# A change to a kernel

A Trainium2 kernel in raw Bass. Each change is traced through the code before it is run; then its result is given, and at the end why.

## The inputs

From the reference program:

~~~python
D_MODEL = 1024
BATCH = 1
SEQ = 256
DEPTH = 1
DEC_BATCH = 8
DEC_SEQ = 1
PAST_LEN = 2048
PAGE_SIZE = 128
N_MEM = 256
SB_HEADS = 8
SB_HEAD_DIM = 64
SB_WIDTH = SB_HEADS * SB_HEAD_DIM
SB_BLOCK = 128
SB_SCALE = SB_HEAD_DIM ** -0.5
SB_BIAS_INIT = -6.0
MEM_HEADS = 4
MEM_HEAD_DIM = 128
MEM_WIDTH = MEM_HEADS * MEM_HEAD_DIM
MEM_SCALE = MEM_HEAD_DIM ** -0.5
RW_HEADS = 8
RW_HEAD_DIM = 64
RW_WIDTH = RW_HEADS * RW_HEAD_DIM
DECAY_LORA = 64
AAA_LORA = 64
GATE_LORA = 128
RW_SPLITS = (RW_WIDTH, RW_WIDTH, RW_WIDTH, DECAY_LORA, AAA_LORA, GATE_LORA)
RW_SHIFT_WIDTH = sum(RW_SPLITS)
RW_GN_EPS = 64e-5
N_EXPERTS = 32
TOP_K = 4
D_FF = D_MODEL
SWIGLU_ALPHA = 1.702
SWIGLU_LIMIT = 7.0
MOE_BLOCK = 128
DN_ALPHA = (2 * DEPTH) ** 0.25
DN_BETA = (8 * DEPTH) ** -0.25
LN_EPS = 1e-5
IN_SPLITS = (SB_WIDTH, SB_WIDTH, SB_WIDTH, MEM_WIDTH, RW_SHIFT_WIDTH, D_MODEL, D_MODEL, D_MODEL)
IN_WIDTH = sum(IN_SPLITS)
kernel_name = 'stickbreak_rwkv7_memxattn_moe_deepnorm_step'
~~~

The reference program's inputs, by name, type and shape:

~~~text
x_prompt: float32 [1, 256, 1024]
x_sample: float32 [8, 1, 1024]
cache_sb_k: float32 [1, 160, 128, 8, 64]
cache_sb_v: float32 [1, 160, 128, 8, 64]
cache_mem_k: float32 [1, 8, 256, 4, 128]
cache_mem_v: float32 [1, 8, 256, 4, 128]
state_rw_shift: float32 [1, 8, 1792]
state_rw_wkv: float32 [1, 8, 8, 64, 64]
page_table: int32 [8, 16]
mem_prompt: float32 [1, 256, 1024]
w_in: float32 [1, 1024, 6912]
sb_bias: float32 [1, 8]
mu_rw: float32 [1, 1792]
w_decay0: float32 [1, 512]
w_decay2: float32 [1, 64, 512]
w_aaa0: float32 [1, 512]
w_aaa2: float32 [1, 64, 512]
w_gate2: float32 [1, 128, 512]
rw_k_k: float32 [1, 512]
rw_k_a: float32 [1, 512]
rw_r_k: float32 [1, 8, 64]
rw_gn_g: float32 [1, 512]
rw_gn_b: float32 [1, 512]
w_mem_kv: float32 [1, 1024, 1024]
w_sb_o: float32 [1, 512, 1024]
w_mem_o: float32 [1, 512, 1024]
w_rw_o: float32 [1, 512, 1024]
w_out: float32 [1, 1024, 1024]
ln1_g: float32 [1, 1024]
ln1_b: float32 [1, 1024]
w_router: float32 [1, 1024, 32]
b_router: float32 [1, 32]
w_gate_up: float32 [1, 32, 1024, 2048]
b_gate_up: float32 [1, 32, 2048]
w_down: float32 [1, 32, 1024, 1024]
b_down: float32 [1, 32, 1024]
ln2_g: float32 [1, 1024]
ln2_b: float32 [1, 1024]
~~~

## The kernel

This version passes the check below. Parts that the changes do not touch are left out, as marked.

~~~python
from contextlib import ExitStack
import numpy as np
import concourse.bass as bass
from concourse import mybir
F32 = mybir.dt.float32
I32 = mybir.dt.int32
ALU = mybir.AluOpType
ACT = mybir.ActivationFunctionType
AX = mybir.AxisListType
P = 128
D = 1024
KT = D // P
NP_TOK = 256
NB = 8
T = NP_TOK + NB
# ... lines 16 to 31 left out
C = 64
# ... lines 33 to 61 left out
    first, last = at_place(it, place)
# ... lines 63 to 68 left out
def psum_plan():
    g = []
    add = lambda name, bank: g.append((name, bank))
# ... lines 72 to 77 left out
            add("params", 0)
            add("shift_in", 1)
            add("later", 2)
        if c == 1:
            add(("qb", 0), 6)
        if c:
            add(("qb", c), 6 + c % 2)
        for ft in range(4 * c, min(4 * c + 4, FT)):
            add(("p", ft), ft % 6)
    add(("cs_s", 0), 5)
    for h in range(MH):
        add(("mk", h), h)
    for tt in range(2):
        add(("mv", tt), (4, 0)[tt])
    for tt in range(3):
        add(("kt", tt), tt)
        add(("vt", tt), 3 + tt)
    for tt in range(2):
        add(("mkt", tt), tt)
    for j in range(4):
        add(("shift_out", j), 2 + j)
    for g4 in range(4):
        for hp in range(2):
            add(("z", g4, hp), ((0, 1), (2, 4))[g4 % 2][hp])
    add(("cs_s", 1), 0)
    for g4 in range(4):
        for hp in range(2):
            add(("cs", g4, hp), ((2, 4), (1, 0))[g4 % 2][hp])
    add("so_s", 5)
    for g4 in range(4):
# ... lines 108 to 118 stand in the diff
    add(("mo", 3), 4)
    for h in range(MH):
        add(("mz", h), 1)
        add(("mpT", h), 2)
    for b in range(NB):
        add(("mqb", b), 0)
    add("mzT", 1)
    add("so_sT", 2)
    add("mpTs", 4)
    for i in range(2):
        add(("mpv", i), (0, 6)[i])
    add("mo_s", 4)
    add("mo_sT", 2)
    six = (0, 1, 2, 4, 5, 6)
    turn = 0
    for nm, n in (("st", 4), ("sa", 4), ("vb", 4),
                  ("so_out", 8), ("ys", 1)):
        for t in range(n):
            add((nm, t), six[turn % 6])
            turn += 1
    def grams(n):
        add(("tab",) + n, six[4])
        add(("tkv",) + n, six[5])
        for hp in range(2):
            add(("g1", hp) + n, six[2 + hp])
        for hp in range(2):
            add(("g2", hp) + n, six[4 + hp])
    grams(RW_PARTS[0])
    for it, n in enumerate(RW_PARTS):
        for hp in range(2):
# ... lines 149 to 191 left out
            self.where[name] = (bank, self.uses[bank])
            self.uses[bank] += 1
class Chain:
    def __init__(self, eng, sem):
        self.eng, self.sem, self.at, self.n = eng, sem, 0, 0
    def __call__(self, ins):
        ins.then_inc(self.sem, 1)
        self.at = self.at + 1
        self.n += 1
        self.eng.wait_ge(self.sem, self.at)
def build(nc, A, O):
    items = slot_items()
    G = Groups(psum_plan())
    ctx = ExitStack()
    with ctx:
        def sb(name, shape, dt=F32):
            return ctx.enter_context(nc.sbuf_tensor(name, shape, dt))
        sems = {}
        def sem(name):
            if name not in sems:
                sems[name] = ctx.enter_context(nc.semaphore(name))
            return sems[name]
        bank = [ctx.enter_context(nc.psum_tensor(f"bank{i}", [P, 512], F32)) for i in range(8)]
        full = [sem(f"bank{i}_full") for i in range(8)]
        free = [sem(f"bank{i}_free") for i in range(8)]
        landed = [sem(f"slot{i}_landed") for i in range(RING)]
        ring = sb("ring", [P, RING, SLOT])
        proj = sb("projT", [P, (FT + KT) * T])
        pT = proj[:, 0:FT * T].rearrange("p (f t) -> p f t", f=FT)
        xT = proj[:, FT * T:].rearrange("p (f t) -> p f t", f=KT)
        memT = sb("memT", [P, KT, T])
        mergedT = memT
        early = sb("early", [P, 4206])
# ... lines 225 to 230 stand in the diff
        psh = early[:, 4080:4206].rearrange("p (t b) -> p t b", b=9)
        ident = sb("ident", [P, P])
        ones = sb("ones", [P, P])
        tri_ge = sb("tri_ge", [P, P])
        tri_lt = sb("tri_lt", [P, P])
        blk = sb("blk", [P, P])
        blk64 = sb("blk64", [P, P])
        idd = sb("idd", [P, 64])
        id32 = sb("id32", [P, NE])
        iota = sb("iota", [P, CAP])
        eps = sb("eps", [P, 2])
        pcol = sb("param_cols", [P, 42 + 2 * KT])
        pick = sb("pick", [P, 15])
        pick4 = sb("pick4", [P, 12])
        sb_bias = sb("sb_bias_bc", [P, SBH])
        pages = sb("pages", [1, NB * PAGES], I32)
        flag = sb("overflow", [P, 1], I32)
        arena = sb("arena", [P, 19220])
        YB = 13070
        def ar(off, *dims):
            n = int(np.prod(dims))
            assert off + n <= 19220
            v = arena[:, off:off + n]
            if len(dims) == 2:
                return v.rearrange("p (a b) -> p a b", a=dims[0])
            if len(dims) == 3:
                return v.rearrange("p (a b c) -> p a b c", a=dims[0], b=dims[1])
            return v
        ktok, vtok = ar(YB, 3, W5), ar(YB + 1536, 3, W5)
        mktok, mvtok = ar(YB + 3072, 2, W5), ar(YB + 4096, 2, W5)
# ... lines 261 to 263 left out
        same = [None] + [ar(9500 + 128 * i, P) for i in range(5)] + [blk[:]]
# ... lines 265 to 276 left out
        LD, AA, KK, KM, GG, BON, T1, T2 = (ar(1056 * i, 4, T) for i in range(8))
# ... lines 278 to 282 left out
        Nt, Tm, Tt, Xm, AK, Tl = (ar(R0 + 5120 + 256 * i, 4, C) for i in range(6))
        Nm = [ar(R0 + 6656 + 512 * i, 4, C) for i in range(2)]
# ... lines 285 to 313 left out
        moe_slot = [ring[:, 0, :], ar(14624, SLOT), ring[:, 2, :], proj[:, 0:SLOT], proj[:, SLOT:2 * SLOT],
                    early[:, 0:SLOT], ring[:, 3, :], ring[:, 1, :]]
        halves = (slice(0, C), slice(C, P))
# ... lines 317 to 366 left out
        def take(eng, name):
            b, use = G.where[name]
            eng.wait_ge(full[b], use + 1)
            return bank[b]
        def gone(eng, name):
            b, use = G.where[name]
            eng.wait_ge(free[b], use + 1)
        def freed_by(name):
            return free[G.where[name][0]]
# ... lines 376 to 401 left out
        def _(sp):
# ... lines 403 to 496 left out
            for i, tt in enumerate(H1_ORDER):
                t0, rows = TOK[tt]
                dst = O["y_prompt"][0, t0:t0 + rows, :] if tt < 2 else O["y_sample"].rearrange("b s d -> (b s) d")
                for half in range(2):
                    c = slice(512 * half, 512 * half + 512)
# ... lines 502 to 505 left out
        def _(g):
# ... lines 507 to 512 left out
            link(g.affine_select(out=ident[:], in_=ident[:], compare_op=ALU.not_equal, fill=1.0, base=0,
                                 pattern=[[-1, P]], channel_multiplier=1))
# ... lines 515 to 520 left out
            sel = lambda m, src, op, base, pat, cm: link(g.affine_select(
                out=m, in_=src, compare_op=op, fill=0.0, base=base, pattern=pat, channel_multiplier=cm))
# ... lines 523 to 526 left out
            link(g.affine_select(out=paged(in_order), in_=paged(in_order), compare_op=ALU.not_equal, fill=1.0, base=0,
                                 pattern=[[-32, 4], [-1, 32]], channel_multiplier=1))
# ... lines 529 to 535 left out
                sel(v, v, ALU.is_ge, m - 1, [[m, P // m], [0, m]], -1)
            for i in range(6):
                lo = ident[:] if i == 0 else same[i]
                for h in halves:
                    ins = g.tensor_tensor(lev[i][h, :], same[i + 1][h, h], lo[h, h], ALU.subtract)
                ins.then_inc(sem("masks"), 1)
            for h in halves:
                link(g.tensor_tensor(m_up[h, :], tri_lt[h, h], blk[h, h], ALU.mult))
                link(g.tensor_tensor(m_upi[h, :], m_up[h, :], ident[h, h], ALU.add))
                link(g.tensor_tensor(m_lo[h, :], blk[h, h], m_upi[h, :], ALU.subtract))
            link(g.tensor_tensor(m_lo[:], m_lo[:], lev[0][:], ALU.mult))
            link(g.tensor_scalar(blk64[:], blk[:], 1.0 / 64, 0.0, ALU.mult, ALU.add))
            link(g.tensor_tensor(idd[:], ident[:, 0:64], ident[:, 64:128], ALU.add))
            link(g.tensor_tensor(id32[:], ident[:, 0:NE], ident[:, NE:2 * NE], ALU.add))
            for i in range(2, 4):
                link(g.tensor_tensor(id32[:], id32[:], ident[:, NE * i:NE * i + NE], ALU.add))
            link(g.iota(iota[:], pattern=[[1, CAP]], base=1, channel_multiplier=0, allow_small_or_imprecise_dtypes=True))
            link(g.memset(scanm[:], 1.0))
            link(g.memset(scanm[:].rearrange("p (c j) -> p c j", j=C)[:, :, 0:1], 0.0))
            link(g.memset(eps[:, 0:1], GN_EPS))
            link(g.memset(eps[:, 1:2], LN_EPS))
            link(g.memset(pick[:], 0.0))
            link(g.memset(pick[:, 7:8], 1.0))
            link(g.memset(pick4[:], 1.0))
            sel(pick4[:], pick4[:], ALU.is_ge, 128, [[-32, 12]], 1)
            sel(pick4[:], pick4[:], ALU.is_ge, 31 - 128, [[32, 12]], -1)
            def own_rows(m, step, offs, n):
                link(g.memset(m, 0.0))
                mv_ = m.rearrange("p (h d) -> p h d", h=n)
                for q in range(4):
                    link(g.affine_select(out=mv_, in_=mv_, compare_op=ALU.not_equal, fill=1.0, base=-step * q - offs,
# ... lines 567 to 572 stand in the diff
            own_rows(m_mem[0], 36, 0, MH)
            for u in range(16, 22):
                second_half(("K", u))
            own_rows(m_mem[1], 36, 16, MH)
            g.sem_inc(sem("masks"), 1)
            for u in range(22, 32):
                second_half(("K", u))
            for u in range(6):
                second_half(("V", u))
            def out(dst, src):
                g.dma_start(dst, src).then_inc(sem("out_done"), 16)
            n_out = 0
            for tt in range(3):
                gone(g, ("kt", tt))
                gone(g, ("vt", tt))
            for nm, src in (("sb_k", ktok), ("sb_v", vtok)):
                out(O[nm + "_prompt"][0, 0].rearrange("(t p) h d -> p t (h d)", p=P), src[:, 0:2, :])
                out(O[nm + "_sample"][0].rearrange("b s h d -> b (s h d)"), src[0:NB, 2, :])
            for tt in range(2):
                gone(g, ("mkt", tt))
                gone(g, ("mv", tt))
            for j in range(4):
                gone(g, ("shift_out", j))
            out(O["mem_k"][0, 0].rearrange("(t p) h d -> p t (h d)", p=P), mktok)
            out(O["mem_v"][0, 0].rearrange("(t p) h d -> p t (h d)", p=P), mvtok)
            out(O["shift_prompt"][0], shout[0:1, :])
            out(O["shift_sample"][0], shout[1:9, :])
            n_out += 8
            for u in range(6, 12):
                second_half(("V", u))
# ... lines 603 to 621 left out
            g.wait_ge(sem("kk_sq"), 1)
# ... lines 623 to 659 left out
            take(g, ("h1T", 1, 1))
# ... lines 661 to 672 left out
        def _(pe):
            opened = [0] * 8
            def start(name):
                b, use = G.where[name]
                assert opened[b] == use, name
                opened[b] += 1
                if use:
                    pe.wait_ge(free[b], use)
                return bank[b]
            def done(name, ins):
                ins.then_inc(full[G.where[name][0]], 1)
# ... lines 684 to 780 left out
            def branches(first, last):
                at = 0
                for name in beside():
                    kind, br, dt = name
                    n = KT if kind == "gate" else 4
                    lo, hi = max(first - at, 0), min(last - at, n)
                    at += n
                    if lo >= hi:
                        continue
                    b = start(name) if lo == 0 else bank[G.where[name][0]]
                    if kind == "gate":
                        arrived(pe, ("gate", br, dt // 4))
                        w = slot(("gate", br, dt // 4)).rearrange("p (k n) -> p k n", k=KT)[:, :, (dt % 4) * P:(dt % 4) * P + P]
                        src = xT
                    else:
                        arrived(pe, ("wo", br))
                        w = slot(("wo", br)).rearrange("p (k n) -> p k n", k=4)[:, :, dt * P:dt * P + P]
                        f0 = (Q0, MQ0)[br]
                        src = pT[:, f0:f0 + 4, :]
                    for k in range(lo, hi):
                        ins = mm(b[:, 0:T], w[:, k, :], src[:, k, :], k == 0, k == n - 1)
                    if hi == n:
                        done(name, ins)
            def sample_values(*units):
                for u in units:
                    bq, j = u // 4, u % 4
                    pe.wait_ge(sem("w_s"), 1 + bq // 4)
                    arrived(pe, ("V", u))
                    b = start(("pv", bq)) if j == 0 else bank[G.where[("pv", bq)][0]]
                    for q in range(4):
                        last = mm(b[32 * q:32 * q + 32, :], zs[:, bq, 4 * j:4 * j + 4, :].rearrange("p n h -> p (n h)"),
                                  unit(("V", u))[:, q, :], j == 0, j == 3)
                    done(("pv", bq), last) if j == 3 else last.then_inc(sem("v_used"), 1)
# ... lines 814 to 852 left out
            def memory_values(h):
                gone(pe, ("mpT", h))
                b = start(("mo", h))
                for mt in range(2):
                    last = mm(b[:, 0:256], mvtok[:, mt, h * P:h * P + P], mpT[:, mt, :], mt == 0, mt == 1)
                done(("mo", h), last)
            def memory_query(bq):
                q_broadcast(("mqb", bq), MQ0, NP_TOK + bq)
            def low_rank(nm):
                pe.wait_ge(sem("lora_in"), 48)
                pe.wait_ge(sem("lora_act"), 2)
                rows = {"dec": slice(0, 64), "aaa": slice(64, 128), "gr": slice(0, 128)}[nm]
                w, tile = (w_gate2, 29) if nm == "gr" else (w_lora, 28)
# ... lines 866 to 868 left out
            def over_heads(nm, src, ready, mat=blk):
                pe.wait_ge(sem(ready), 1)
                for t in range(4):
                    b = start((nm, t))
                    done((nm, t), mm(b[:, 0:src.shape[2]], mat[:], src[:, t, :], True, True))
            scores(0)
            scores(1)
            sample_values(0)
            scores(2)
            scores(3)
            branches(0, 8)
            sample_values(1)
            branches(8, 12)
            sample_values(2)
            branches(12, 16)
            sample_values(3)
            branches(16, 20)
            sample_values(4)
            branches(20, 24)
            sample_values(5)
            selection_sums(1)
            sample_values(6)
            later_sums(0)
            branches(24, 28)
            sample_values(7)
            later_sums(1)
            branches(28, 32)
            sample_sum(0)
            sample_values(8)
            later_sums(2)
            sample_values(9)
            later_sums(3)
            sample_values(10)
# ... lines 902 to 905 left out
            sample_values(11)
            values(1)
            sample_sum(1)
            branches(32, 36)
            sample_values(12)
            values(2)
            sample_values(13)
            values(3)
            memory_scores(0)
            sample_values(14)
            memory_query(0)
            branches(36, 40)
            sample_values(15)
            sample_sum(2)
            memory_query(1)
            memory_turn(0)
            branches(40, 44)
            sample_values(16, 17)
            memory_values(0)
            branches(44, 48)
            sample_values(18)
            memory_scores(1)
            memory_query(2)
            sample_values(19)
            low_rank("dec")
            memory_query(3)
            sample_sum(3)
            sample_values(20)
            low_rank("aaa")
            memory_turn(1)
            sample_values(21)
            low_rank("gr")
            branches(48, 52)
            memory_values(1)
            branches(52, 56)
            sample_values(22)
            memory_scores(2)
# ... lines 943 to 956 stand in the diff
            sample_sum(5)
            memory_query(6)
            sample_values(28, 29)
            sample_values(30, 31)
            over_heads("bon", T1, "rk_prod")
            memory_turn(3)
            memory_values(3)
            memory_query(7)
            sample_sum(6)
            sample_sum(7)
            pe.wait_ge(sem("zm"), 1)
            b = start("mzT")
            for mt in range(2):
                last = tr(b[0:32, mt * P:mt * P + P], zm[:, mt, :])
            done("mzT", last)
            def row_to_features(name, row):
                gone(pe, row)
                b = start(name)
                for t in range(4):
                    last = tr(b[:, NB * t:NB * t + NB], orow[0:NB, t * P:t * P + P], NB)
                done(name, last)
            row_to_features("so_sT", "so_s")
            for g4 in range(4):
                gone(pe, ("so", g4))
            gone(pe, "so_sT")
            branches(64, 72)
            pe.wait_ge(sem("mps"), 1)
            b = start("mpTs")
            for mt in range(2):
                last = tr(b[:, 32 * mt:32 * mt + 32], mps[0:32, mt * P:mt * P + P], 32)
            done("mpTs", last)
            branches(72, 80)
# ... lines 989 to 1003 left out
            branches(80, 112)
# ... lines 1005 to 1010 left out
            branches(112, 136)
            flat = lambda a: a.rearrange("p t b v -> p t (b v)")
            over_heads("sa", flat(S1), "s_kk")
            branches(136, 148)
            over_heads("vb", flat(S2), "s_v")
            branches(148, 160)
# ... lines 1017 to 1027 left out
            for t in range(4):
                for bp in range(4):
                    c0 = 8 * t + 2 * bp
                    last = mm(b[:, c0:c0 + 2], S1[:, t, 2 * bp:2 * bp + 2, :].rearrange("p b v -> p (b v)"),
                              blk[:, 0:P:64], True, True)
            done(("ys", 0), last)
            hats = {"A": KK, "B": AA, "K": KM, "R": pT[:, RW0:RW0 + 4, :]}
            def turned_hats(n, nm):
                tt, hh = n
                b = start((nm,) + n)
                for i, src in enumerate({"tab": (KK, AA), "tkv": (KM, pT[:, 24:28, :])}[nm]):
# ... lines 1039 to 1041 left out
            def grams(n, nm):
                tt, hh = n
                bs = [start((nm, hp) + n) for hp in range(2)]
                for i, lr in enumerate({"g1": ("BA", "AB"), "g2": ("BR", "KA"), "g3": ("KR",)}[nm]):
                    for tl in range(2):
                        last = []
                        for hp in range(2):
                            rows = slice(64 * hp, 64 * hp + 64)
                            for cc, h in enumerate(halves):
                                cols = slice(tt * P + C * cc, tt * P + C * cc + C)
                                ins = mm(bs[hp][h, P * i + C * tl:P * i + C * tl + C], hats[lr[0]][rows, 2 * hh + tl, cols],
# ... lines 1053 to 1056 left out
            def in_chunks(b, left, right):
                for u in range(4):
                    for h in halves:
                        last = mm(b[h, C * u:C * u + C], left(u)[h], right(u)[h], True, True)
                return last
            def group_mean(i):
# ... lines 1063 to 1066 left out
                for j in range(NORMS[i][1] - NORMS[i][0]):
                    last = mm(in_bank(b, i)[:, j, :], blk64[:], normed_part(T1, i)[:, j, :], True, True)
                done(("gm", i), last)
            def group_variance(i):
                pe.wait_ge(sem("y_sq"), i + 1)
                b = start(("gv", i))
                for j in range(NORMS[i][1] - NORMS[i][0]):
                    last = mm(in_bank(b, i)[:, j, :], blk64[:], normed_part(T2, i)[:, j, :], True, True)
# ... lines 1075 to 1080 left out
            for it, n in enumerate(RW_PARTS):
# ... lines 1082 to 1085 left out
                branches(*at_place(it, "start"))
                pe.wait_ge(sem("T_ready"), it + 1)
                for lv in range(5):
# ... lines 1089 to 1093 left out
                    branches(*at_place(it, f"X{lv}"))
# ... lines 1095 to 1111 left out
                done(("MV",) + n, in_chunks(b, lambda j: AK[:, 2 * (j % 2) + j // 2, :], lambda j: tokKV[:, 1, C * j:C * j + C]))
                branches(*at_place(it, "MV"))
# ... lines 1114 to 1125 left out
                branches(*at_place(it, "WT"))
                gone(pe, ("WT",) + n)
                def state_in_chunk(cc):
                    c = 2 * tt + cc
                    rows = slice(64 * cc, 64 * cc + 64)
# ... lines 1131 to 1138 left out
                def state_change(cc):
                    rows = slice(64 * cc, 64 * cc + 64)
# ... lines 1141 to 1161 left out
                for tl, t in enumerate(tiles):
                    for cc in range(2):
                        c = 2 * tt + cc
                        mm(b[:, P * tl + 64 * cc:P * tl + 64 * cc + 64], Sb[c % 3][:, t, :],
                           pT[:, RW0 + t, c * C:c * C + C], cc == 0, True, skip_group_check=True)
# ... lines 1167 to 1177 left out
            branches(248, 252)
            group_mean(2)
            branches(252, 256)
# ... lines 1181 to 1274 left out
            def up(d, n, ei, j):
# ... lines 1276 to 1280 left out
                if j == 0:
                    for hf in range(2):
                        for x in range(2):
                            rows = slice(NE * (2 * hf + x), NE * (2 * hf + x) + NE)
# ... lines 1285 to 1403 left out
        def _(act):
            link = Chain(act, sem("act_chain"))
            def move(name, dst, src_of, func=ACT.Copy, **k):
                b = take(act, name)
                act.activation(dst, src_of(b), func, **k).then_inc(freed_by(name), 1)
# ... lines 1409 to 1471 left out
            def memory_weights(h):
                act.wait_ge(sem("mem_max"), h + 1)
                b = take(act, ("mz", h))
# ... lines 1475 to 1477 left out
                ins.then_inc(freed_by(("mz", h)), 1)
            def memory_turned(h):
                move(("mpT", h), mpT.rearrange("p a b -> p (a b)"), lambda b: b[:, :])
            def memory_values(h):
                move(("mo", h), pT[:, MQ0 + h, 0:256], lambda b: b[:, 0:256])
# ... lines 1483 to 1485 left out
            for g4 in range(4):
                exp_scores(g4)
            gate_sums(0, (0,))
            log_pages(1)
            for g4 in range(4):
                log_scores(g4)
            gate_sums(0, (1, 2))
            page_weights(1)
            gate_sums(0, (3,))
            for g4 in range(4):
                weights(g4)
            for g4 in range(4):
                values(g4)
            act.wait_ge(sem("arena_clear"), 1)
            memory_weights(0)
            gate_sums(0, (4,))
            memory_turned(0)
            memory_values(0)
            gate_sums(0, (5,))
            memory_weights(1)
            act.wait_ge(sem("mixed"), 1)
            act.activation(pT[0:64, 28, :], pT[0:64, 28, :], ACT.Tanh).then_inc(sem("lora_act"), 1)
            act.activation(pT[:, 29, :], pT[:, 29, :], ACT.Sigmoid).then_inc(sem("lora_act"), 1)
            for t in range(4):
                move(("dec", t), LD[:, t, :], lambda b: b[:, 0:T], ACT.Sigmoid, bias=col(DE0 + t))
            for t in range(4):
                move(("aaa", t), AA[:, t, :], lambda b: b[:, 0:T], ACT.Sigmoid, bias=col(AA0 + t))
            for t in range(4):
                move(("gr", t), GG[:, t, :], lambda b: b[:, 0:T])
            memory_turned(1)
# ... lines 1516 to 1523 stand in the diff
            memory_weights(3)
            memory_turned(3)
            memory_values(3)
            act.wait_ge(sem("cum"), 1)
            act.activation(T2[:, :, 0:256], T2[:, :, 0:256], ACT.Exp, scale=DECAY)
            act.activation(LD[:, :, 256:T], LD[:, :, 256:T], ACT.Exp, scale=DECAY)
            act.activation(LD[:, :, 0:256], T1[:, :, 0:256], ACT.Exp, scale=DECAY).then_inc(sem("act_chain"), 1)
            link.at = link.at + 1
            act.wait_ge(sem("act_chain"), link.at)
            act.activation(T1[:, :, 0:256], T1[:, :, 0:256], ACT.Exp, scale=-DECAY).then_inc(sem("decays"), 1)
            move("so_s", orow[0:NB, :], lambda b: b[0:NB, :])
            move("so_sT", pT[:, Q0:Q0 + 4, NP_TOK:T], lambda b: b[:, 0:32].rearrange("p (t b) -> p t b", t=4))
            act.wait_ge(sem("mem_max_s"), 1)
            b = take(act, "mzT")
            act.activation(mps[0:32, :], b[0:32, 0:256], ACT.Exp, scale=MEM_SCALE, bias=mst[0:32, 8:9],
                           accum_out=mst[0:32, 9:10]).then_inc(freed_by("mzT"), 1)
            for dt in range(2):
                move(("o", 0, dt), mergedT[:, dt, :], lambda b: b[:, 0:T])
            move("mpTs", mpTs.rearrange("p a b -> p (a b)"), lambda b: b[:, 0:64])
            for dt in range(2, 4):
                move(("o", 0, dt), mergedT[:, dt, :], lambda b: b[:, 0:T])
            move("mo_s", orow[0:NB, :], lambda b: b[0:NB, :])
            move("mo_sT", pT[:, MQ0:MQ0 + 4, NP_TOK:T], lambda b: b[:, 0:32].rearrange("p (t b) -> p t b", t=4))
            gate_sigmoid(0)
            def beside_moves(it, place):
                for kind, br, dt in ending_at(it, place):
                    if kind == "o":
                        if dt >= 3:
                            act.wait_ge(sem("branch_summed"), KT + dt - 2)
                        move(("o", 1, dt), o_mem[dt % 3], lambda b: b[:, 0:T])
# ... lines 1554 to 1568 left out
            b = take(act, ("ys", 0))
            for hp in range(2):
                for b2 in range(2):
                    ins = act.activation(T1[64 * hp:64 * hp + 64, :, 256 + b2:T:2],
                                         b[64 * b2:64 * b2 + 64, 0:32].rearrange("p (t b h) -> p t b h", t=4, b=4)[:, :, :, hp],
                                         ACT.Copy)
            ins.then_inc(freed_by(("ys", 0)), 1)
            def deviations(i):
                move(("gv", i), normed_part(T2, i), lambda b: in_bank(b, i), ACT.Sqrt, bias=eps[:, 0:1])
# ... lines 1578 to 1581 left out
            for it, n in enumerate(RW_PARTS):
# ... lines 1583 to 1598 left out
                move(("Y",) + n, T1[:, 2 * hh:2 * hh + 2, tt * P:tt * P + P], lambda b: b[:, 0:256].rearrange("p (a b) -> p a b", a=2))
# ... lines 1600 to 1603 left out
            def norm_deviation(i):
# ... lines 1605 to 1610 left out
                act.activation(st_[0:rows, 8 * tt + 2:8 * tt + 3], st_[0:rows, 8 * tt + 1:8 * tt + 2], ACT.Sqrt,
# ... lines 1612 to 1672 left out
        def _(v):
            link = Chain(v, sem("dve_chain"))
            tt_, ts, stt = v.tensor_tensor, v.tensor_scalar, v.scalar_tensor_tensor
            def move(name, dst, src_of):
                b = take(v, name)
                v.tensor_copy(dst, src_of(b)).then_inc(freed_by(name), 1)
# ... lines 1679 to 1682 left out
            def page_scores(u):
                b_, j = u // 4, u % 4
                if j == 0:
                    q = take(v, ("qb", b_))
# ... lines 1687 to 1691 left out
                if j == 3:
                    prod_.then_inc(freed_by(("qb", b_)), 1)
# ... lines 1694 to 1722 left out
            def page_arguments(i):
                b = take(v, ("cs_s", i))
                by_token = lambda a: a.rearrange("p (a t h) -> p a t h", t=4, h=SBH)
                tt_(by_token(sa_), by_token(half_of(i)),
                    b[:, 0:P].rearrange("p (a h) -> p a h", h=SBH).unsqueeze(2).to_broadcast([P, 16, 4, SBH]),
                    ALU.subtract).then_inc(freed_by(("cs_s", i)), 1)
# ... lines 1729 to 1759 left out
            def less_later(g4):
                for hp in range(2):
                    b = take(v, ("cs", g4, hp))
                    tt_(zps[g4][:, hp, :], zps[g4][:, hp, :], b[:, 0:384], ALU.subtract).then_inc(freed_by(("cs", g4, hp)), 1)
                for hp in range(2):
                    gone(v, ("cs", g4, hp))
                ts(zps[g4], zps[g4], 0.0, None, ALU.min).then_inc(sem("arg_p"), 1)
# ... lines 1767 to 1769 left out
            def keep_own(bq):
                b = take(v, ("pv", bq))
                if bq >= 2:
                    v.wait_ge(sem("pv_summed"), bq - 1)
                tt_(pvm[bq % 2], b[:, :], m_page[:], ALU.mult).then_inc(freed_by(("pv", bq)), 1)
                gone(v, ("pv", bq))
                v.sem_inc(sem("pv_kept"), 1)
            def cached_scores(b_):
                name = ("mK", b_ // 4)
                q = take(v, ("mqb", b_))
                arrived(v, name)
                k = slot(name).rearrange("p (b m f) -> p b m f", b=4, m=2)[:, b_ % 4]
                tt_(k, k, q[:, :].unsqueeze(1).to_broadcast([P, 2, W5]), ALU.mult).then_inc(freed_by(("mqb", b_)), 1)
# ... lines 1783 to 1788 left out
            def memory_max(h):
                b = take(v, ("mz", h))
                link(v.reduce_max(mst[:, 0:2], b[:, :].rearrange("p (a b) -> p a b", a=2), AX.X))
                ts(mst[:, 2:4], mst[:, 0:2], -MEM_SCALE, None, ALU.mult).then_inc(sem("mem_max"), 1)
            def memory_norm(h):
                gone(v, ("mz", h))
                link(v.reciprocal(mst[:, 6:8], mst[:, 4:6]))
                for qt in range(2):
                    ins = ts(mp[:, qt, :], mp[:, qt, :], mst[:, 6 + qt:7 + qt], None, ALU.mult)
# ... lines 1798 to 1820 left out
            def mix(g0):
                n = min(4, RWT - g0)
                p = pT[:, RW0 + g0:RW0 + g0 + n, :]
                d = T1[:, 0:n, :]
                tt_(d[:, :, 1:256], p[:, :, 0:255], p[:, :, 1:256], ALU.subtract)
                ts(d[:, :, 0:1], p[:, :, 0:1], -1.0, None, ALU.mult)
                link(tt_(d[:, :, 256:T], shT[:, g0:g0 + n, :], p[:, :, 256:T], ALU.subtract))
                for i in range(n):
                    ins = stt(p[:, i, :], d[:, i, :], col(MU + g0 + i), p[:, i, :], ALU.mult, ALU.add)
                link(ins)
            def per_tile(dst, src, c0, op=ALU.mult, op1=None, s2=None):
                for t in range(4):
                    if op1 is None:
                        ins = ts(dst[:, t, :], src[:, t, :], col(c0 + t), None, op)
                    else:
                        ins = ts(dst[:, t, :], src[:, t, :], s2, col(c0 + t), op, op1)
                return ins
            memory_max(0)
            gone(v, "shift_in")
            for g4 in range(4):
                gone(v, ("so", g4))
            mix(12)
            v.sem_inc(sem("mixed"), 1)
            cached_scores(0)
            memory_norm(0)
            keep_own(3)
            cached_scores(1)
            memory_max(1)
            mix(4)
            cached_scores(2)
            memory_norm(1)
            mix(0)
            keep_own(4)
            mix(8)
            cached_scores(3)
            link(per_tile(KK, Kx, KKp))
            tt_(T1, KK, KK, ALU.mult).then_inc(sem("kk_sq"), 1)
# ... lines 1858 to 1873 stand in the diff
            link(stt(KM, T2, 1.0, Kx, ALU.add, ALU.mult))
            link(tt_(T1, R, KM, ALU.mult))
            per_tile(T1, T1, RKp).then_inc(sem("rk_prod"), 1)
            memory_max(3)
            memory_norm(3)
            keep_own(6)
            for t in range(4):
                b = take(v, ("bon", t))
                tt_(BON[:, t, :], b[:, 0:T], Vx[:, t, :], ALU.mult).then_inc(freed_by(("bon", t)), 1)
            link(tt_(AA, KK, AA, ALU.mult))
            for t in range(4):
                gone(v, ("dec", t))
                ins = v.tensor_tensor_scan(T1[:, t, 0:256], scanm[:], LD[:, t, 0:256], 0.0, ALU.mult, ALU.add)
            link(ins)
            tt_(T2[:, :, 0:256], T1[:, :, 0:256], LD[:, :, 0:256], ALU.subtract).then_inc(sem("cum"), 1)
            cached_scores(6)
            cached_scores(7)
            keep_own(7)
            v.wait_ge(sem("mk_used"), 2)
            v.sem_inc(sem("zm"), 1)
            b = take(v, "mzT")
            link(v.reduce_max(mst[0:32, 10:11], b[0:32, 0:256], AX.X))
            ts(mst[0:32, 8:9], mst[0:32, 10:11], -MEM_SCALE, None, ALU.mult).then_inc(sem("mem_max_s"), 1)
            gone(v, "mzT")
            link(v.reciprocal(mst[0:32, 11:12], mst[0:32, 9:10]))
            ts(mps[0:32, :], mps[0:32, :], mst[0:32, 11:12], None, ALU.mult).then_inc(sem("mps"), 1)
            v.wait_ge(*full_of("so_s"))
            for i in range(2):
                b = take(v, ("mpv", i))
                tt_(pvm[i], b[:, :], m_mem[i], ALU.mult).then_inc(freed_by(("mpv", i)), 1)
# ... lines 1904 to 1907 left out
            pr = slice(0, 256)
            stt(KK[:, :, pr], KK[:, :, pr], -1.0, T2[:, :, pr], ALU.mult, ALU.mult)
            tt_(AA[:, :, pr], AA[:, :, pr], T1[:, :, pr], ALU.mult)
            tt_(KM[:, :, pr], KM[:, :, pr], T1[:, :, pr], ALU.mult)
# ... lines 1912 to 1915 left out
            for t in range(4):
                ins = tt_(S1[:, t], St[:, t], sv1(KK, t), ALU.mult)
# ... lines 1918 to 1921 left out
            for nm, coef, op in (("sa", AA, ALU.subtract), ("vb", KM, ALU.add)):
                for t in range(4):
                    b = take(v, (nm, t))
                    tt_(S1[:, t], b[:, :].rearrange("p (b v) -> p b v", b=NB), sv1(coef, t), ALU.mult).then_inc(freed_by((nm, t)), 1)
# ... lines 1926 to 1940 left out
            m2 = lambda m: m[:].unsqueeze(1).to_broadcast([P, 2, C])
            m4 = lambda m: m[:].unsqueeze(1).to_broadcast([P, 4, C])
            part = lambda b, i: b[:, P * i:P * i + P].rearrange("p (a b) -> p a b", a=2)
            units = lambda b: b[:, 0:256].rearrange("p (a b) -> p a b", a=4)
            def next_level(it, lv):
                tt_(Nm[lv % 2], Nt, m4(lev[lv + 1]), ALU.mult).then_inc(sem("Nm_ready"), 1)
            def first_blocks(it):
                n = RW_PARTS[it]
                for hp in range(2):
                    u = slice(2 * hp, 2 * hp + 2)
                    b = take(v, ("g1", hp) + n)
                    tt_(Nt[:, u], part(b, 0), m2(m_up), ALU.mult)
                    tt_(Tm[:, u], part(b, 1), m2(m_lo), ALU.mult).then_inc(freed_by(("g1", hp) + n), 1)
                for hp in range(2):
                    gone(v, ("g1", hp) + n)
                link(tt_(Tt, Nt, m4(lev[0]), ALU.mult))
# ... lines 1957 to 1959 left out
            def other_products(it):
                n = RW_PARTS[it]
                for hp in range(2):
                    u = slice(2 * hp, 2 * hp + 2)
                    b = take(v, ("g2", hp) + n)
                    for h in halves:
                        tt_(RBs[it % 2][h, u, h], part(b, 0)[h], m2(m_upi)[h], ALU.mult)
                    tt_(AK[:, u], part(b, 1), m2(m_up), ALU.mult).then_inc(freed_by(("g2", hp) + n), 1)
                for hp in range(2):
                    u = slice(2 * hp, 2 * hp + 2)
                    b = take(v, ("g3", hp) + n)
                    for h in halves:
                        ins = tt_(RKs[it % 2][h, u, h], part(b, 0)[h], m2(m_upi)[h], ALU.mult)
                    ins.then_inc(freed_by(("g3", hp) + n), 1)
            def centre(i):
                b = take(v, ("gm", i))
                t1 = normed_part(T1, i)
                tt_(t1, t1, in_bank(b, i), ALU.subtract).then_inc(freed_by(("gm", i)), 1)
                gone(v, ("gm", i))
                tt_(normed_part(T2, i), t1, t1, ALU.mult).then_inc(sem("y_sq"), 1)
            def inverse_deviations(i, js):
                gone(v, ("gv", i))
                t2 = normed_part(T2, i)[:, js, :]
                link(v.reciprocal(t2, t2))
            def normed(i):
                t0, t1, c0, c1 = NORMS[i]
                for t in range(t0, t1):
                    ins = stt(T1[:, t, c0:c1], T1[:, t, c0:c1], col(GNG + t), T2[:, t, c0:c1], ALU.mult, ALU.mult)
                link(ins)
                for t in range(t0, t1):
                    ins = stt(T1[:, t, c0:c1], T1[:, t, c0:c1], col(GNB + t), BON[:, t, c0:c1], ALU.add, ALU.add)
                link(ins)
                tt_(normed_part(R, i), normed_part(T1, i), normed_part(GG, i), ALU.mult).then_inc(sem("rw_tile"), 1)
            first_blocks(0)
            for it, n in enumerate(RW_PARTS):
# ... lines 1995 to 1999 left out
                for lv in range(5):
                    if lv < 4:
                        next_level(it, lv + 1)
                        b = take(v, ("TX", lv) + n)
                        tt_(Tm, Tm, units(b), ALU.add).then_inc(freed_by(("TX", lv) + n), 1)
                        gone(v, ("TX", lv) + n)
                    b = take(v, ("XT", lv) + n)
                    if lv < 4:
                        tt_(Tt, Tt, units(b), ALU.add).then_inc(freed_by(("XT", lv) + n), 1)
                    else:
# ... lines 2010 to 2012 left out
                        ins.then_inc(freed_by(("XT", lv) + n), 1)
# ... lines 2014 to 2016 left out
                    elif it == 3 and lv in (0, 2):
                        inverse_deviations(0, slice(lv, lv + 2))
                gone(v, ("Z",) + n)
                def decay_state(cc):
                    c = 2 * tt + cc
                    b = take(v, ("dS", cc) + n)
                    tt_(tS, b[:, 0:256].rearrange("p (a b) -> p a b", a=2), Sb[c % 3][:, 2 * hh:2 * hh + 2, :],
                        ALU.add).then_inc(freed_by(("dS", cc) + n), 1)
# ... lines 2025 to 2027 left out
                for cc in range(2):
                    c = 2 * tt + cc
                    rows = slice(64 * cc, 64 * cc + 64)
                    if c == 0:
                        v.wait_ge(sem("arena_clear"), 2)
                    for tl in range(2):
                        ins = ts(PM[:, tl, :], blk[:], LD[:, 2 * hh + tl, C * c + C - 1:C * c + C], None, ALU.mult)
                    link(ins)
                    b = take(v, ("U", cc) + n)
                    tt_(Us.rearrange("p a b -> p (a b)")[rows], b[rows, 0:256], Zs.rearrange("p a b -> p (a b)")[rows],
                        ALU.add).then_inc(freed_by(("U", cc) + n), 1)
# ... lines 2039 to 2044 left out
            inverse_deviations(1, slice(0, 2))
            normed(1)
            centre(2)
            inverse_deviations(2, slice(0, 2))
# ... lines 2049 to 2051 left out
            for dt in range(KT):
                b = take(v, ("o", 2, dt))
                tt_(gate_at(dt), b[:, 0:T], gate_at(dt), ALU.mult).then_inc(freed_by(("o", 2, dt)), 1)
# ... lines 2055 to 2058 left out
            def norm_mean(tt, halves):
                if halves == 2:
                    ts(stat_of(tt, 3), stat_of(tt, 0), stat_of(tt, 5), -1.0 / D, ALU.add, ALU.mult).then_inc(sem("mean"), 1)
                else:
                    ts(stat_of(tt, 3), stat_of(tt, 0), -1.0 / D, None, ALU.mult).then_inc(sem("mean"), 1)
            natural = lambda a: a.rearrange("r (p k) -> r p k", k=KT)
            def norm_apply(x, tt, i, g_, b_, ready):
# ... lines 2066 to 2075 left out
                link(v.reciprocal(s(4), s(2)))
# ... lines 2077 to 2079 left out
                else:
                    for half in range(2):
                        c = slice(512 * half, 512 * half + 512)
                        stt(xr_[:, c], u[:, c], s(4), b_[0:rows, c], ALU.mult, ALU.add).then_inc(sem(ready), 1)
            def scaled_logits(tt):
                rows = TOK[tt][1]
                b = take(v, ("logit", tt))
                l_ = lg[0:rows, tt, 0:NE]
                link(stt(l_, wr_sums[0:rows, 0, :], stat_of(tt, 3), b[0:rows, 0:NE], ALU.mult, ALU.add))
                stt(l_, l_, stat_of(tt, 4), wr_sums[0:rows, 1, :], ALU.mult, ALU.add).then_inc(freed_by(("logit", tt)), 1)
# ... lines 2090 to 2093 left out
            def begin_sums(i):
# ... lines 2095 to 2097 left out
                ts(natural(yacc[0:rows, tt, :]), h1[0:rows, tt, :].rearrange("r (k p) -> r p k", k=KT), ALPHA, None,
                   ALU.mult).then_inc(sem("y_begun"), 1)
            for i, tt in enumerate(H1_ORDER):
                rows = TOK[tt][1]
                if tt == 2:
                    v.wait_ge(sem("y_zero"), 1)
                    b = take(v, "res_s")
                    for half in range(2):
                        c = slice(512 * half, 512 * half + 512)
# ... lines 2107 to 2111 left out
                    ins.then_inc(freed_by("res_s"), 1)
                    gone(v, "res_s")
                else:
                    for half in range(2):
                        b = take(v, ("res", tt, half))
                        c = slice(512 * half, 512 * half + 512)
                        stt(xres[0:rows, tt, c], xres[0:rows, tt, c], ALPHA, b[0:rows, :], ALU.mult, ALU.add,
                            accum_out=stat_of(tt, (0, 5)[half])).then_inc(freed_by(("res", tt, half)), 1)
# ... lines 2120 to 2125 left out
                if i == 0:
                    b = take(v, "router_sums")
                    v.tensor_copy(wr_sums[:, 0, :], b[:, 0:NE])
                    tt_(wr_sums[:, 1, :], b[:, NE:2 * NE], brt, ALU.add).then_inc(freed_by("router_sums"), 1)
# ... lines 2130 to 2139 left out
            ts(stat(0), mxv[:, :, 0], -1.0, None, ALU.mult).then_inc(sem("logits"), 1)
# ... lines 2141 to 2143 left out
            ts(stat(2), stat(1), -1.0, 4.0, ALU.mult, ALU.add)
# ... lines 2145 to 2155 left out
            link(v.reciprocal(stat(4), stat(3)))
            link(tt_(W_, E, each(stat(4)), ALU.mult))
            v.sem_inc(sem("weights_ready"), 1)
            b = take(v, "rank")
            stt(pos[:, 0:2, 0:NE], b[:, 0:2 * NE].rearrange("p (t e) -> p t e", t=2), 1.0, sel[:, 0:2, 0:NE], ALU.add, ALU.mult)
            stt(pos[0:NB, 2, 0:NE], b[0:NB, 2 * NE:3 * NE], 1.0, sel[0:NB, 2, 0:NE], ALU.add, ALU.mult).then_inc(freed_by("rank"), 1)
# ... lines 2162 to 2168 left out
            def pair(p, it, gathers, more=True):
# ... lines 2170 to 2179 left out
                def swiglu(u):
# ... lines 2181 to 2183 left out
                    ts(g_, chunk[:, 0:512:2], LIMIT, None, ALU.min).then_inc(sem("g_ready"), 1)
                    ts(l_, chunk[:, 1:512:2], LIMIT, -LIMIT, ALU.min, ALU.max).then_inc(sem("swiglu_step"), 1)
# ... lines 2186 to 2194 left out
                for i, (b, tt, half) in enumerate(((0, 0, 0), (1, 0, 1), (7, 1, 0), (0, 1, 1))):
                    c = slice(512 * half, 512 * half + 512)
# ... lines 2197 to 2199 left out
                for half in range(2):
                    c = slice(512 * half, 512 * half + 512)
# ... lines 2202 to 2208 left out
            b = take(v, "count")
            v.reduce_max(st_[:, 5:6], b[:, 0:NE], AX.X).then_inc(freed_by("count"), 1)
# ... lines 2211 to 2219 left out
            with v.If(over > CAP):
                with v.Fori(0, ROUNDS) as r:
                    ts(pos, pos, float(-CAP), None, ALU.add).then_inc(sem("pos_moved"), 1)
# ... lines 2223 to 2229 left out
            def residual(tt):
                rows = TOK[tt][1]
                if tt == 2:
                    v.wait_ge(sem("last_full"), 1)
                    for half in range(2):
                        c = slice(512 * half, 512 * half + 512)
                        ins = stt(yacc[0:NB, 2, c], yacc[0:NB, 2, c], 1.0, bank[3][64 * half:64 * half + NB, :], ALU.mult, ALU.add,
                                  accum_out=stat_of(tt, (0, 5)[half]))
                else:
                    for half in range(2):
                        c = slice(512 * half, 512 * half + 512)
# ... lines 2241 to 2272 left out
~~~

## The check

Each version is built for the chip and then run in the instruction-level simulator with its race detector on. The run must end, and the outputs must be finite and agree with the reference within bounds. A version can fail by a data race, a semaphore race, a deadlock, NaN or inf, wrong values, a read of memory that it has not written, or a refusal by the build. The simulator fills memory that was never written with NaN and refuses most reads of bytes that still belong to an earlier tile.

## Change 1, to the kernel above

~~~diff
--- before.py
+++ after.py
@@ -108,11 +108,16 @@
         add(("so", g4), (2, 4, 1, 0)[g4])
     for b in range(NB):
         add(("pv", b), 6 + b % 2)
-    after_gate = {5: ("dec", "aaa", "gr"), 6: ("kn",), 7: ("bon",)}
+    after_gate = {5: ("dec", "aaa", "gr"), 6: (), 7: ("bon",)}
     for i, name in enumerate(beside()):
         add(name, 3 if i < KT else (3, 7)[i % 2])
         if i in after_gate:
+            if i == 7:
+                for t in range(4):
+                    add(("ki", t), 4)
             add(("mo", i - 5), 4)
+            if i == 6:
+                add("kn", 3)
             for nm in after_gate[i]:
                 for t in range(4):
                     add((nm, t), (3, 4)[t % 2])
@@ -225,6 +230,7 @@
         lev = [early[:, P * i:P * i + C] for i in range(6)]
         m_up, m_upi, m_lo = (early[:, 768 + P * i:768 + P * i + C] for i in range(3))
         scanm = early[:, 1152:1408]
+        head_rows = early[:, 0:256].rearrange("p (h x d) -> p h x d", h=2, x=2)[:, :, 1, :]
         m_page, w_lora, w_gate2 = (early[:, 1408 + W5 * i:1408 + W5 * i + W5] for i in range(3))
         zs = early[:, 2944:3968].rearrange("p (b n h) -> p b n h", b=NB, n=PAGES)
         shT = early[:, 3968:4080].rearrange("p (t b) -> p t b", b=NB)
@@ -567,6 +573,10 @@
                                          pattern=[[-1, n], [0, W5 // n]], channel_multiplier=1))
             for u in range(4, 10):
                 second_half(("K", u))
+            link(g.memset(head_rows, 0.0))
+            for q in range(4):
+                link(g.affine_select(out=head_rows, in_=head_rows, compare_op=ALU.not_equal, fill=1.0, base=-32 * q,
+                                     pattern=[[-16, 2], [0, 64]], channel_multiplier=1))
             own_rows(m_page[:], 40, 0, SBH)
             for u in range(10, 16):
                 second_half(("K", u))
@@ -943,14 +953,28 @@
             sample_values(23)
             sample_sum(4)
             pe.wait_ge(sem("masks"), 7)
-            over_heads("kn", T1, "kk_sq")
+            pe.wait_ge(sem("kk_sq"), 1)
+            b = start("kn")
+            for t in range(4):
+                last = mm(b[32 * t:32 * t + 32, 0:T], blk[:, 0:P:4], T1[:, t, :], True, True)
+            done("kn", last)
             memory_turn(2)
             memory_query(4)
             branches(56, 60)
-            sample_values(24, 25)
-            memory_values(2)
+            def inverse_norm(t):
+                pe.wait_ge(sem("kn_inverse"), 1)
+                rows = slice(32 * t, 32 * t + 32)
+                b = start(("ki", t))
+                done(("ki", t), mm(b[:, 0:T], head_rows[rows], T2[rows, 0, :], True, True))
+            inverse_norm(0)
+            sample_values(24)
+            inverse_norm(1)
+            sample_values(25)
+            inverse_norm(2)
             memory_query(5)
             branches(60, 64)
+            inverse_norm(3)
+            memory_values(2)
             sample_values(26)
             memory_scores(3)
             sample_values(27)
@@ -1516,8 +1540,7 @@
             memory_values(1)
             gate_sums(0, (6,))
             memory_weights(2)
-            for t in range(4):
-                move(("kn", t), T2[:, t, :], lambda b: b[:, 0:T], ACT.Sqrt)
+            move("kn", T2[:, 0, :], lambda b: b[:, 0:T], ACT.Sqrt)
             memory_turned(2)
             memory_values(2)
             gate_sums(0, (7,))
@@ -1858,16 +1881,16 @@
             memory_max(2)
             memory_norm(2)
             keep_own(5)
+            gone(v, "kn")
+            link(ts(T2[:, 0, :], T2[:, 0, :], 1e-12, None, ALU.max))
+            v.reciprocal(T2[:, 0, :], T2[:, 0, :]).then_inc(sem("kn_inverse"), 1)
             for t in range(4):
-                gone(v, ("kn", t))
-            link(ts(T2, T2, 1e-12, None, ALU.max))
-            v.reciprocal(T2[:, 0, :], T2[:, 0, :])
+                b = take(v, ("ki", t))
+                tt_(KK[:, t, :], KK[:, t, :], b[:, 0:T], ALU.mult).then_inc(freed_by(("ki", t)), 1)
             cached_scores(4)
-            v.reciprocal(T2[:, 1, :], T2[:, 1, :])
-            v.reciprocal(T2[:, 2, :], T2[:, 2, :])
             cached_scores(5)
-            link(v.reciprocal(T2[:, 3, :], T2[:, 3, :]))
-            link(tt_(KK, KK, T2, ALU.mult))
+            for t in range(4):
+                gone(v, ("ki", t))
             for t in range(4):
                 gone(v, ("aaa", t))
             link(per_tile(T2, AA, KAp, ALU.add, ALU.mult, -1.0))
~~~

### Trace

1. The diff in order.
 - Plan: `("kn", t)` in banks 3 and 4 becomes a single `"kn"` in bank 3 after the i == 6 gate. Four `("ki", t)` are added in bank 4 before `("mo", 2)`.
 - `head_rows`: a view of `early`, columns 0..255, the x = 1 halves.
 - Pool: a memset and four `affine_select` fill `head_rows`.
 - PE: `over_heads("kn")` becomes four 32-row matmuls. `inverse_norm(0..3)` is spread between sample_values, `memory_query(5)` and `branches(60, 64)`; `memory_values(2)` moves later.
 - ACT: one Sqrt into `T2[:, 0, :]`.
 - DVE: one max and one reciprocal with new semaphore `kn_inverse`, then four multiplies of KK by `("ki", t)`. `cached_scores(4)` and `(5)` follow, then waits on the freed `ki`.

2. Plan order against PE start order. `start` asserts `opened[b] == use`. Gates take 8 steps each, so gate 6 is steps 48..56 and gate 7 is 56..64.
 - Bank 3 in the plan: gate 6, kn, gate 7, bon 0, bon 2. PE: `branches(48, 52)`, `branches(52, 56)`, `start("kn")`, `branches(56, 60)`, later bon. These match.
 - Bank 4 in the plan: mo 1, ki 0, 1, 2, 3, mo 2, bon 1, bon 3, mo 3. PE: `memory_values(1)`, inverse_norm 0 to 3, `memory_values(2)`, bon, `memory_values(3)`. These match, so no assertion fires.

3. Does `head_rows` overlap live masks? `lev[i]` is columns 128i..128i+63, so lev 0 and 1 hold 0..63 and 128..191. With x = 1, `head_rows` is 64..127 and 192..255. `m_up` starts at 768. They are disjoint. The writer is linked on Pool, ahead of the `g.sem_inc(sem("masks"), 1)` that follows six lev increments, which makes 7. PE has `pe.wait_ge(sem("masks"), 7)` before use. This closes.

4. Values. The kn matmul uses `blk[:, 0:P:4]`: 32 columns, column j standing for feature 4j, so j < 16 sums head 0 and j >= 16 sums head 1. Tile t lands on partitions 32t..32t+31. The selects place 1.0 where p = 32q + 16h, so row 32t feeds the 64 columns of head 0 and row 32t+16 feeds head 1. For t = 3 the rows are 96 and 112. `mm(b[:, 0:T], head_rows[rows], T2[rows, 0, :])` therefore yields the inverse norm of each feature's head. T is 264, 1056 bytes, within the 2 KiB bank. Operands start at 0, 32, 64, 96, which the Trainium skill allows for row and column tiles.

5. The four kn matmuls each have the start flag set. The skill's PSUM page says a first matmul clears bits per bank and written 32-partition quadrant. The outputs use separate quadrants, so none clears another. All 128 partitions are written before `done`.

6. T2 ordering. ACT writes `T2[:, 0, :]` and frees kn; DVE `gone(v, "kn")`, a linked max, then a reciprocal incrementing `kn_inverse` to 1. Each `inverse_norm` waits for 1. KK's multiply uses PSUM as one input and SBUF as the other, legal on DVE. The overwrite `per_tile(T2, AA, ...)` follows the take of ki 3, after PE's last T2 read. The increment by KK's readers is covered by the `gone` of all four ki. No race appears here.

7. Can the DVE reach the reciprocal? It needs `memory_max(2)` (scores 2 issued before), `memory_norm(2)` (ACT's `memory_weights(2)` precedes its kn move), and `keep_own(5)` with units 20..23 already issued through `sample_values(23)`. PE's kn needs `kk_sq`, produced earlier. PE then runs `memory_turn(2)`, whose DVE half is done, and `memory_query(4)`, whose bank 0 predecessor mqb 3 was freed by `cached_scores(3)`. `branches(56, 60)` needs kn freed by ACT. So inverse_norm(0) is reached.

8. Do the interleaved orders of PE and DVE from here agree?
 - PE: ki 0, sample_values(24), ki 1, sample_values(25), ki 2, `memory_query(5)`, `branches(60, 64)`, ki 3.
 - DVE: take ki 0, take ki 1, take ki 2, take ki 3, `cached_scores(4)`, `cached_scores(5)`.
 - ki 0 is filled, DVE frees it; ki 1's start waits for that free and gets it; ki 2 likewise. pv 6 sits on bank 6, whose previous user pv 4 was freed by `keep_own(4)`.
 - `memory_query(5)` is `q_broadcast(("mqb", bq), MQ0, NP_TOK + bq)` for mqb 5. The plan says `add(("mqb", b), 0)`, so mqb 5 reuses bank 0 right after mqb 4. `start` waits `pe.wait_ge(free[b], use)`, which counts mqb 4's release.

9. Who releases mqb 4? Only `tt_(k, k, q[:, :]..., ALU.mult).then_inc(freed_by(("mqb", b_)), 1)` in `cached_scores(4)` on DVE. That now stands after the loop whose t = 3 trip does `take(v, ("ki", 3))`. The full count of bank 4 for ki 3 comes from `inverse_norm(3)`, which PE issues after `memory_query(5)`. The cycle is PE at free[0], DVE at full[4]. DVE cannot pass ki 3 and PE cannot pass mqb 5. In the old order `cached_scores(4)` stood between reciprocals and needed nothing from PE beyond `memory_query(4)`.

10. Could another release close this? free[0] gets one increment per use, and all earlier uses of bank 0 are counted in `use`. No later user of bank 0 can be released first, because PE opens them in order. The body of `q_broadcast` is left out. It must open the planned bank, as later `start` calls on bank 0 such as the `six` users assert `opened[b] == use`, and DVE's take of mqb requires its full count. Its bank wait cannot be skipped through `start`.

11. Is anything met sooner? ACT proceeds to `memory_values(2)` and merely waits for mo 2. Pool's `kk_sq` wait is satisfied. The new operands are legal and finite, and the places before the stall closed in steps 2 to 7. The cycle depends only on program order, so it is expected on every schedule. The forecast is a hang with PE waiting for mqb 4's release and DVE waiting for ki 3.

Verdict before the run: it deadlocks (chance of passing: 3 in 100).

### Result

The version was refused by the build.

~~~text
AssertionError: matmul: the stationary operand (lhsT) lowers to [[4206, 32], [128, 2], [1, 64]], which must be a [K, M] pattern with exactly one free dimension (got 3 dims including the partition dim); slice or rearrange lhsT so its free dims merge (the compiler back end: "RHS AP can only have one free dimension")
  line 682, in build: @block.tensor
  line 969, in _: inverse_norm(0)
  line 968, in inverse_norm: done(("ki", t), mm(b[:, 0:T], head_rows[rows], T2[rows, 0, :], True, True))
  line 694, in <lambda>: mm = lambda out, l, r, first, last, **k: pe.matmul(out, l, r, start=first, stop=last, **k)
~~~

## Trying a fix

The build refuses lhsT of `inverse_norm(0)`. In the message, 4206 is the row step of `early`, 32 the count of `rows`, and [128, 2], [1, 64] are `head_rows`: two runs of 64 columns, 128 apart because the x = 0 halves hold `lev`. They cannot merge into one free dimension, so the new `head_rows` view used as a 128-column stationary operand set it off. A repair must give each matmul's stationary operand one free dimension. Splitting at head h, into output partitions 0..63 and 64..127, keeps the masks and takes no new SBUF. `blk[:, 0:P:4]` already has one free dimension. The refusal also hides the deadlock of step 9: mqb 5 waits for `cached_scores(4)`, which stands behind ki 3. `memory_query(5)` must follow `inverse_norm(3)`.

~~~diff
--- before.py
+++ after.py
@@ -966,5 +966,7 @@
                 rows = slice(32 * t, 32 * t + 32)
                 b = start(("ki", t))
-                done(("ki", t), mm(b[:, 0:T], head_rows[rows], T2[rows, 0, :], True, True))
+                for x, h in enumerate(halves):
+                    last = mm(b[h, 0:T], head_rows[rows, x, :], T2[rows, 0, :], True, True)
+                done(("ki", t), last)
             inverse_norm(0)
             sample_values(24)
@@ -972,7 +974,7 @@
             sample_values(25)
             inverse_norm(2)
-            memory_query(5)
             branches(60, 64)
             inverse_norm(3)
+            memory_query(5)
             memory_values(2)
             sample_values(26)
~~~

Each stationary operand becomes 32 rows by one run of 64 columns. The two outputs lie in different quadrants, so neither start flag clears the other's bits, and `done` follows the second. The DVE can then finish ki 3 and reach `cached_scores(4)` before PE asks for mqb 5; bank orders stay as planned. The risks are the 32-by-64 tile at row 96, the unbuilt ACT and DVE lines, and left-out ring waits; they seem small. Chance of passing: 83 in 100.

The patched version passed the check.

The run confirms that the two edits together build and pass; it was a check, not a run on a chip. No run tested either edit alone, so the cycle of step 9 rests on the code. The patch cures the refusal. It adds one matmul per tile, eight for ki where the change had four, and `memory_query(5)` now follows `branches(60, 64)` and `inverse_norm(3)`. The try's "must" for that move is too strong: by the code, `cached_scores(4)` placed before the take of ki 3 on DVE would break the cycle too, though no run tested it.

## Why change 1 failed

The rule that decides the case is the build's: the stationary operand of a plain matmul like this kernel's (no `perf_mode=DoubleRow`) must lower to exactly one free dimension, once its free dims merge. It comes from the message. Before the change, `over_heads("kn", T1, "kk_sq")` passed the whole of `blk` through `mat[:]`, one contiguous run, and no mask view with a gap was a stationary operand there.

The second fault follows a rule of program order, read from the code and shown by no run: an engine that waits for another must not hold back what that other needs first. Before the change, `cached_scores(4)` stood between reciprocals that needed nothing more from PE.

On a chip. The build refuses this version, so no program exists and nothing reaches a chip.

The trace in hindsight. Step 4 quoted `mm(b[:, 0:T], head_rows[rows], T2[rows, 0, :])` and tested its values, size and start partitions, but never its free pattern. Step 3 used the gapped columns only to rule out overlap. Step 11's "The new operands are legal and finite" is false of this operand's pattern. So are its conclusion that the places before the stall closed and its forecast of a hang: the build's refusal comes first. `blk[:, 0:P:4]`, the other new stationary slice, is strided yet has a single free dimension.

The cycle in steps 8 to 10 holds on the printed lines, given that the left-out body of `q_broadcast` opens its bank through `start`, as step 10 argues, but the refused version never ran. The patched version does not have it, because `inverse_norm(3)` now precedes `memory_query(5)`. The trace made it the verdict only because the refusal was missed.

To carry over. When a change makes a sliced or rearranged view the stationary operand of a matmul, write out its step and count pairs and check that the free dims merge into one. Do this before tracing semaphores, since the build meets it first.
